# A change to a kernel

A Trainium2 kernel in Tile. Each change is traced through the code before it is run; then its result is given, and at the end why.

## The inputs

From the reference program:

~~~python
D_MODEL = 1024
BATCH = 1
SEQ = 256
DEPTH = 2
MIX_WIDTH = D_MODEL
GDN_HEADS = 4
GDN_HEAD_DIM = 128
GDN_WIDTH = GDN_HEADS * GDN_HEAD_DIM
GDN_CONV = 4
GDN_CHUNK = 64
NSA_HEADS = 8
NSA_KV_HEADS = 2
NSA_HEAD_DIM = 64
NSA_WIDTH = NSA_HEADS * NSA_HEAD_DIM
NSA_KV_WIDTH = NSA_KV_HEADS * NSA_HEAD_DIM
CMP_LEN = 32
CMP_STRIDE = 16
CMP_HIDDEN = 2 * NSA_HEAD_DIM
SEL_BLOCK = 64
N_SELECT = 16
WINDOW = 512
Q_BLOCK = 128
ROPE_THETA = 500000.0
ROT_DIM = NSA_HEAD_DIM // 4
D_FF = 2816
N_ADA = 9
NORM_EPS = 1e-6
IN_SIZES = (3 * GDN_WIDTH, GDN_WIDTH, GDN_HEADS, GDN_HEADS,
            NSA_WIDTH, NSA_KV_WIDTH, NSA_KV_WIDTH, NSA_KV_WIDTH,
            NSA_KV_WIDTH, NSA_KV_WIDTH, NSA_KV_WIDTH, 3 * NSA_HEADS)
IN_WIDTH = sum(IN_SIZES)
kernel_name = "hybrid_gdn_nsa_macaron_adaln"
~~~

The reference program's inputs, by name, type and shape:

~~~text
x: float32 [1, 256, 1024]
c: float32 [1, 1024]
positions: int32 [1, 256]
ada_w: float32 [2, 1024, 9216]
ada_b: float32 [2, 9216]
norm_g: float32 [2, 3, 1024]
ffn_w_in: float32 [2, 2, 1024, 5632]
ffn_w_out: float32 [2, 2, 2816, 1024]
mix_w_in: float32 [2, 1024, 3360]
gdn_conv_w: float32 [2, 4, 1536]
gdn_a_log: float32 [2, 4]
gdn_dt_bias: float32 [2, 4]
gdn_norm_g: float32 [2, 128]
cmp_pe_k: float32 [2, 32, 64]
cmp_w1_k: float32 [2, 2048, 128]
cmp_w2_k: float32 [2, 128, 64]
cmp_pe_v: float32 [2, 32, 64]
cmp_w1_v: float32 [2, 2048, 128]
cmp_w2_v: float32 [2, 128, 64]
nsa_norm_g: float32 [2, 64]
mix_w_out: float32 [2, 1024, 1024]
final_norm_g: float32 [1024]
~~~

## The kernel

This version passes the check below. Parts that the changes do not touch are left out, as marked.

~~~python
from contextlib import ExitStack
import concourse.bass as bass
import concourse.tile as tile
from concourse import mybir
from concourse._compat import with_exitstack
F32 = mybir.dt.float32
F32R = mybir.dt.float32r
BF16 = mybir.dt.bfloat16
I32 = mybir.dt.int32
U8 = mybir.dt.uint8
AF = mybir.ActivationFunctionType
OP = mybir.AluOpType
# ... lines 13 to 15 left out
T = 256
DEPTH = 2
KT = 8
DFF = 2816
NF = 22
# ... lines 21 to 48 left out
def kernel_body(ctx: ExitStack, tc: tile.TileContext, A: dict, out: bass.AP, dbg=None):
    nc = tc.nc
    V, S, G, PE = nc.vector, nc.scalar, nc.gpsimd, nc.tensor
    dbg = dbg or {}
    cst = ctx.enter_context(tc.tile_pool(name="cst", bufs=1))
    wp = ctx.enter_context(tc.tile_pool(name="wp", bufs=1))
    work = ctx.enter_context(tc.tile_pool(name="work", bufs=1))
    hpool = work
    ps = ctx.enter_context(tc.tile_pool(name="ps", bufs=1, space=PSUM))
    def fr(ap):
        return ap.bitcast(F32)
# ... lines 60 to 62 left out
    def acc():
        return ps.tile([128, 512], F32, tag="acc", name="acc", bufs=4)
    def sm():
        return ps.tile([128, 512], F32, tag="sm", name="sm", bufs=4)
# ... lines 67 to 74 left out
    nc.sync.dma_start(early[80:128], dram("norm_g", 0, [[128, 48], [1, 128]]))
    ident = CC[:, C_ID:C_ID + 128]
    U1 = CC[:, C_U:C_U + 128]
    W1 = CC[:, C_W:C_W + 128]
# ... lines 79 to 84 stand in the diff
        items.append(("a", (l, p), None, None))
    def full(raw, shape, pat):
        n = 1
        for s in shape:
            n *= s
        v = raw[:, :n]
        return v.rearrange(f"p ({pat}) -> p {pat}", **dict(zip(pat.split(), shape)))
    def ffn_in_items(l, i):
        for u in range(11):
            def dma(raw, u=u):
                r = full(raw, (8, 2, 256), "k s c")
# ... lines 96 to 98 left out
                            nc.sync.dma_start(r[:, :, s, j * 128:(j + 1) * 128],
                                              dram("ffn_w_in", s * DFF + j * 128, [[2 * DFF, 128], [128 * 2 * DFF, 8], [1, 128]]))
                    return
# ... lines 102 to 109 stand in the diff
            for kh in range(2):
                def dma(raw, u=u, kh=kh):
# ... lines 112 to 119 stand in the diff
            def dma(raw):
# ... lines 121 to 133 stand in the diff
        unit("z", 1536, 512, False)
        def dma(raw):
            r = full(raw, (2, 16, 128), "y k c")
            for y, nm in enumerate("kv"):
                nc.sync.dma_start(r[:, y], dram(f"cmp_w1_{nm}", l * 2048 * 128, [[128, 128], [128 * 128, 16], [1, 128]]))
        items.append(("c", ("cw", l), dma, None))
    def mix_out_items(l):
        for u in range(2):
            def dma(raw, u=u):
                r = full(raw, (8, 512), "k c")
                nc.sync.dma_start(r[:, 0:4], dram("mix_w_out", l * D * D + u * 512, [[D, 128], [128 * D, 4], [1, 512]]))
                for g in range(2):
# ... lines 146 to 153 stand in the diff
        order = []
        for l in range(DEPTH):
            for f in (lambda: ffn_in_items(l, 0), lambda: ffn_out_items(l, 0), lambda: mix_in_items(l),
# ... lines 157 to 165 left out
        for n, l, i, j in plan:
            for h in range(2):
                at.setdefault(n + h, []).append((l, 6 * i + 2 * j + h))
        for n, w in enumerate(ws):
            for p in at.pop(n, []):
                a_item(*p)
# ... lines 172 to 178 stand in the diff
            kind, name, dma, _ = items[st["dma"]]
            raw = wp.tile([128, 4096], F32, tag="raw", name="raw", bufs=RAWB)
            if kind != "a":
                dma(raw)
            else:
                l, p = name
                for h in range(2):
                    nc.sync.dma_start(full(raw, (8, 512), "k c")[:, 4 * h:4 * h + 4],
                                      dram("ada_w", l * D * 9 * D + h * 4 * 128 * 9 * D + p * 512,
                                           [[9 * D, 128], [128 * 9 * D, 4], [1, 512]]))
            st["raw"][st["dma"]] = raw
            st["dma"] += 1
    def produce():
        i, j = st["next"]
        issue_dma()
        kind, name, _, subs = items[i]
        if kind == "c":
            st["whole"] = (name, i, st["raw"][i])
            st["next"] = (i + 1, 0)
            return
        raw = st["raw"][i]
        if kind == "a":
            ada_piece(name, raw)
            j = 0
# ... lines 203 to 210 stand in the diff
            V.tensor_tensor(lw, src, fr(h), op=OP.subtract)
            st["made"].append(((name, j), h, lw))
            n = len(subs)
        if j + 1 < n:
            st["next"] = (i, j + 1)
        else:
            st["next"] = (i + 1, 0)
            del st["raw"][i]
            if "whole" not in st:
                st["done"] = i + 1
            issue_dma()
    def whole(name):
        while "whole" not in st:
            produce()
        assert st["whole"][0] == name
        return st["whole"][2]
    def whole_done():
        i = st.pop("whole")[1]
        st["done"] = st["next"][0]
        issue_dma()
    def more():
        i = st["next"][0]
        return i < len(items) and not ("whole" in st and i >= st["whole"][1] + RAWB)
    def take(name, j):
        while not st["made"]:
            produce()
        key, h, lw = st["made"].pop(0)
        assert key == (name, j), (key, name, j)
        while len(st["made"]) < SPB - 1 and more():
            produce()
        run_deferred()
        return h, lw
    def run_deferred():
        d, st["deferred"] = st["deferred"], []
        for n, f in d:
            if n <= 0:
                f()
            else:
                st["deferred"].append((n - 1, f))
    mod = [cst.tile([128, 72], F32, name=f"mod{l}") for l in range(DEPTH)]
# ... lines 251 to 254 left out
    convw = cst.tile([128, 128], F32, name="convw")
# ... lines 256 to 260 left out
    def late_vectors():
        r = work.tile([128, 2, 128], F32, tag="nsq", name="late", bufs=2)
        G.dma_start(r[0:8, 0], dram("final_norm_g", 0, [[128, 8], [1, 128]]))
        G.dma_start(r[8:10, 0], dram("gdn_norm_g", 0, [[128, 2], [1, 128]]))
        for g in range(2):
            G.dma_start(r[10:12, 0, g * 64:(g + 1) * 64], dram("nsa_norm_g", 0, [[64, 2], [1, 64]]))
        G.dma_start(r[12:44, 0], dram("cmp_pe_k", 0, [[128, 32], [1, 128]]))
        G.dma_start(r[44:116, 0], dram("ada_b", 9 * D, [[128, 72], [1, 128]]))
        G.dma_start(r[0:96, 1], dram("gdn_conv_w", 0, [[128, 96], [1, 128]]))
        G.dma_start(r[96:128, 1], dram("cmp_pe_v", 0, [[128, 32], [1, 128]]))
        q = sm()
        PE.transpose(q[:, 0:116], r[0:116, 0], ident[0:116, 0:116])
        PE.transpose(q[:, 128:256], r[:, 1], ident)
        V.tensor_copy(lcols, q[:, 0:116])
        V.tensor_copy(convw, q[:, 128:256])
# ... lines 276 to 279 left out
    def ada_piece(lp, raw):
        l, p = lp
        r = full(raw, (8, 512), "k c")
        if l == 0 and p < 2:
            q = acc()
            for k in range(8):
                PE.matmul(q[0:1, :], cond[:, k:k + 1], r[:, k], start=(k == 0), stop=(k == 7))
            row = wp.tile([1, 512], F32, tag="adt", name="row")
            S.activation(row, q[0:1, :], AF.Copy)
            q = acc()
            for j in range(4):
                PE.matmul(q[:, j:j + 1], row[0:1, j * 128:(j + 1) * 128], ones[0:1, 0:1], start=True, stop=True)
            V.tensor_add(mod[l][:, 4 * p:4 * p + 4], q[:, 0:4], adab[l][:, 4 * p:4 * p + 4])
            return
        a = wp.tile([128, 512], F32, tag="ada", name="ada", bufs=2)
        V.tensor_scalar(a, r[:, 0], cond[:, 0:1], None, op0=OP.mult)
        for k in range(1, 8):
            V.scalar_tensor_tensor(a, r[:, k], cond[:, k:k + 1], a, op0=OP.mult, op1=OP.add)
        tr = wp.tile([128, 512], F32, tag="adt", name="adt")
        V.transpose(tr, a)
        if p % 2 == 0:
            st["ar"] = wp.tile([128, 2, 16], F32, tag="adr", name="adr", bufs=2)
        V.tensor_reduce(st["ar"][:, p % 2], tr.rearrange("p (c i) -> p c i", i=32), axis=AX.X, op=OP.add)
        if p % 2 == 1:
            ar = st["ar"]
            def fin():
                q = sm()
# ... lines 307 to 313 stand in the diff
    half = cst.tile([128, 8], F32, name="half")
    V.memset(half, -0.5)
    halfp = cst.tile([128, 8], F32, name="halfp")
# ... lines 317 to 322 left out
    def load_x():
        xr = work.tile([128, 2, D], F32, tag="hl", name="xr")
        for b in range(2):
            nc.sync.dma_start(xr[:, b], dram("x", b * 128 * D, [[D, 128], [1, D]]))
        for kk in range(4):
            q = acc()
            for k in range(2):
                for b in range(2):
                    PE.transpose(q[:, k * 256 + b * 128:k * 256 + (b + 1) * 128],
                                 xr[:, b, (2 * kk + k) * 128:(2 * kk + k + 1) * 128], ident)
            S.activation(xT[:, 2 * kk:2 * kk + 2], q.rearrange("p (k t) -> p k t", k=2), AF.Copy)
    nst = {}
# ... lines 335 to 351 stand in the diff
        else:
            sq = work.tile([128, T], F32, tag="nsq", name="nsq", bufs=2)
            S.activation(sq, xT[:, m], AF.Square)
            if last:
                nst["sq"] = sq
            else:
                G.tensor_add(nst["S"], nst["S"], sq)
    def norm_cols():
        q = sm()
        for b in range(2):
            o = q[:, b * 128:(b + 1) * 128]
            PE.matmul(o, nst["S"][:, b * 128:(b + 1) * 128], ones, start=True, stop=False)
            PE.matmul(o, nst["sq"][:, b * 128:(b + 1) * 128], ones, start=False, stop=True)
        v = work.tile([128, 2], F32, tag="nv", name="nv", bufs=2)
        V.tensor_scalar(v, q[:, 0:256:128], 1.0 / D, EPS, op0=OP.mult, op1=OP.add)
        r = work.tile([128, 2], F32, tag="nr", name="nr", bufs=2)
        G.tensor_tensor(r, v, half[:, 0:2], op=OP.pow)
        return r
    def norm_rows():
        r = norm_cols()
        q = sm()
        for b in range(2):
            PE.matmul(q[:, b * 128:(b + 1) * 128], r[:, b:b + 1].to_broadcast([128, 128]), ident, start=True, stop=True)
        return q
    def norm_modulate(l, i):
        with tc.high_priority(offset=PRI):
# ... lines 378 to 451 stand in the diff
                    V.scalar_tensor_tensor(xT[:, m], qs[j][:, 0:256], gate[:, m:m + 1], xT[:, m], op0=OP.mult, op1=OP.add)
                    norm_add(m, m == KT - 1)
    CS = cst.tile([128, 2, 16], F32, name="CS")
    SN = cst.tile([128, 2, 16], F32, name="SN")
    gl = cst.tile([128, DEPTH, 2, 4], F32, name="gl")
    def mix_consts():
        for s in range(7):
            for a in range(2):
                V.tensor_scalar(LM[:, a, s], CC[:, C_LV:C_LV + 128], float((s + 1) * (1 - 2 * a)), None, op0=OP.is_equal)
        for l in range(DEPTH):
            G.dma_start(gl[:, l, 0], dram("gdn_a_log", l * 4, [[0, 128], [1, 4]]))
            G.dma_start(gl[:, l, 1], dram("gdn_dt_bias", l * 4, [[0, 128], [1, 4]]))
        pi = cst.tile([128, 2], I32, name="pi")
        G.dma_start(pi, dram("positions", 0, [[1, 128], [128, 2]]))
        V.tensor_copy(identb, ident)
        V.tensor_scalar(mask_kq, W1, NEG, None, op0=OP.mult)
        up = work.tile([128, 128], F32, tag="nsq", name="up", bufs=2)
        V.tensor_sub(up, U1, ident)
        V.tensor_scalar(mask_qk, up, NEG, None, op0=OP.mult)
        V.tensor_copy(cmask, CC[:, C_CM:C_CM + 128].rearrange("p (b c) -> p b c", b=2))
        pf = cst.tile([128, 2], F32, name="pf")
        V.tensor_copy(pf, pi)
        ang = cst.tile([128, 2, 16], F32, name="ang")
        inv = CC[:, C_INV:C_INV + 8]
        for b in range(2):
            V.tensor_scalar(ang[:, b, 0:8], inv, pf[:, b:b + 1], None, op0=OP.mult)
            V.tensor_copy(ang[:, b, 8:16], ang[:, b, 0:8])
        n = cst.tile([128, 2, 16], F32, name="angn")
        big = 12582912.0
        V.tensor_scalar(n, ang, 0.15915494309189535, None, op0=OP.mult)
        V.tensor_scalar(n[:, :, 8:16], n[:, :, 8:16], 0.25, None, op0=OP.add)
        V.tensor_scalar(n, n, big, None, op0=OP.add)
        V.tensor_scalar(n, n, big, None, op0=OP.subtract)
        import numpy as np
        c1 = 6.28125
        c2 = float(np.float32(int((2 * np.pi - c1) * 2 ** 18) / 2 ** 18))
        c3 = float(np.float32(2 * np.pi - c1 - c2))
        for c in (c1, c2, c3):
            V.scalar_tensor_tensor(ang, n, -c, ang, op0=OP.mult, op1=OP.add)
        V.tensor_scalar(ang[:, :, 8:16], ang[:, :, 8:16], float(np.float32(np.pi / 2)), None, op0=OP.add)
        lim = 3.1415925
        V.tensor_scalar(ang, ang, lim, -lim, op0=OP.min, op1=OP.max)
        sc = cst.tile([128, 2, 16], F32, name="sc")
        S.activation(sc, ang, AF.Sin)
        for b in range(2):
            for h in range(2):
                V.tensor_copy(CS[:, b, 8 * h:8 * h + 8], sc[:, b, 8:16])
# ... lines 499 to 504 stand in the diff
        mix_out(l, *y)
    def mix_body(l, hh, hl, work):
        outer = hpool
        M = {}
# ... lines 509 to 516 left out
        G.memset(vp, 0.0)
        qkv = work.tile([128, 12, T], F32, tag="qkv", name="qkv")
        sz = work.tile([128, 4, T], F32, tag="sz", name="sz")
        def ytiles():
# ... lines 521 to 550 stand in the diff
                S.activation(qn[:, b, 0:4, 0], qs[b][:, 8:264].rearrange("p (r d) -> p r d", r=4), AF.Copy)
# ... lines 552 to 571 stand in the diff
            for b in range(2):
                S.activation(qn[:, b, 3, 1], qs[b][:, 0:64], AF.Copy)
                S.activation(kn[:, b, 0:3].rearrange("p a g d -> p (a g d)"), qs[b][:, 64:448], AF.Copy)
            yield
            qs = nat("n2", 408)
            for b in range(2):
                for g in range(2):
                    V.tensor_copy(vp[:, b, 0, g, g * 64:(g + 1) * 64], qs[b][:, g * 64:(g + 1) * 64])
                    V.tensor_copy(vp[:, b, 1, g, g * 64:(g + 1) * 64], qs[b][:, 256 + g * 64:256 + (g + 1) * 64])
                S.activation(kn[:, b, 3].rearrange("p g d -> p (g d)"), qs[b][:, 128:256], AF.Copy)
                V.tensor_copy(gr[:, b].rearrange("p h c -> p (h c)"), qs[b][:, 384:408])
            M["nat"] = True
            yield
            for j in range(2):
                q = proj_t("z", j)
                S.activation(sz[:, 2 * j:2 * j + 2], q.rearrange("p (h t) -> p h t", h=2), AF.Silu)
                V.tensor_scalar(sz[:, 2 * j:2 * j + 2], sz[:, 2 * j:2 * j + 2], lcols[:, 8 + l:9 + l], None, op0=OP.mult)
                yield
            M["z"] = True
# ... lines 591 to 594 left out
        def beta_g():
            e = small("e1")
            S.activation(e, ba[:, :, 0:4], AF.Exp, scale=-1.0)
            V.tensor_scalar(e, e, 1.0, None, op0=OP.add)
# ... lines 599 to 601 left out
            xa = small("xa")
            V.tensor_tensor(xa, ba[:, :, 4:8], gl[:, l, 1][:, None, :].to_broadcast([128, 2, 4]), op=OP.add)
            ab = small("ab")
            V.scalar_tensor_tensor(ab, xa, -1.0, xa, op0=OP.mult, op1=OP.max)
# ... lines 606 to 615 left out
            for k in range(7, 0, -1):
                V.scalar_tensor_tensor(p, p, 1.0 / (2 * k + 1), s2, op0=OP.add, op1=OP.mult)
            V.scalar_tensor_tensor(p, p, 1.0, s, op0=OP.add, op1=OP.mult)
            V.tensor_scalar(p, p, 2.0, None, op0=OP.mult)
            V.scalar_tensor_tensor(p, xa, 0.0, p, op0=OP.max, op1=OP.add)
            V.scalar_tensor_tensor(gg, p, -1.0, nea[:, None, :].to_broadcast([128, 2, 4]), op0=OP.mult, op1=OP.mult)
        def bc(ap, n):
            return ap[:, :, None].to_broadcast([ap.shape[0], ap.shape[1], n])
        def gdn():
            while not M.get("qkv"):
                yield "wait"
            qT, kT, vT = qkv[:, 0:4], qkv[:, 4:8], qkv[:, 8:12]
            def sums(src, o):
                sq = work.tile([128, 4, T], F32, tag="gm", name="sq")
                S.activation(sq, src, AF.Square)
                for b in range(2):
                    q = sm()
                    for h in range(4):
                        PE.matmul(q[:, h * 128:(h + 1) * 128], sq[:, h, b * 128:(b + 1) * 128], ones, start=True, stop=True)
                    V.tensor_scalar(o[:, b], q[:, 0:512:128], EPS, None, op0=OP.add)
            ss = small("ss")
            sums(kT, ss)
            yield
# ... lines 639 to 642 left out
            G.tensor_tensor(rt.rearrange("p b h -> p (b h)"), ss.rearrange("p b h -> p (b h)"), halfp, op=OP.pow)
            qst = small("qst")
            sums(qT, qst)
            V.tensor_scalar(qst, qst, 128 * EPS, None, op0=OP.mult)
            yield
# ... lines 648 to 654 stand in the diff
                if c == 1:
                    PE.matmul(q, W1, bc(gg[:, 0], 128), start=True, stop=False)
                    PE.matmul(q, ones, gm[:, 1], start=False, stop=True)
                else:
                    PE.matmul(q, W1, gm[:, c // 2], start=True, stop=False)
                    PE.matmul(q, identb, mk, start=False, stop=True)
# ... lines 661 to 667 stand in the diff
                for q, src in ((q1, kT), (q2, qT)):
                    PE.matmul(q[:, 0:256], kT[:, h, 0:128], src[:, h], start=True, stop=True)
                    PE.matmul(q[:, 256:384], kT[:, h, 128:256], src[:, h, 128:256], start=True, stop=True)
                for b in range(2):
                    V.scalar_tensor_tensor(NT[:, b, h], q1[:, 256 * b:256 * b + 128], wneg[:, b, h:h + 1], dec[:, h, 2 * b],
                                           op0=OP.mult, op1=OP.mult)
# ... lines 674 to 680 stand in the diff
                    PE.transpose(q[:, h * 128:(h + 1) * 128], vT[:, h, b * 128:(b + 1) * 128], ident)
                V.tensor_tensor(vs[:, b], q.rearrange("p (h t) -> p h t", h=4), bc(rt[:, b], 128), op=OP.mult)
                yield
            TVP = work.tile([128, 3, 2, 4, 128], F32, tag="qkv", name="TVP")
            Tt, Vt, Pt = TVP[:, 0], TVP[:, 1], TVP[:, 2]
            def lm(a, s):
                return LM[:, a, s][:, None, :].to_broadcast([128, 4, 128])
            for b in range(2):
                G.tensor_copy(Vt[:, b], ident[:, None, :].to_broadcast([128, 4, 128]))
                V.copy_predicated(Vt[:, b], lm(1, 0), NT[:, b])
            for b in range(2):
                q = sm()
                for h in range(4):
                    PE.transpose(q[:, h * 128:(h + 1) * 128], Vt[:, b, h], ident)
                S.activation(Tt[:, b], q.rearrange("p (h t) -> p h t", h=4), AF.Copy)
            yield
            for s in range(1, 7):
                pt = [None, None]
                for b in range(2):
                    q = sm()
# ... lines 701 to 703 left out
                    S.activation(pt[b], q.rearrange("p (h t) -> p h t", h=4), AF.Copy)
                    yield
                for b in range(2):
                    qv = sm()
                    for h in range(4):
                        PE.matmul(qv[:, h * 128:(h + 1) * 128], pt[b][:, h], Vt[:, b, h], start=True, stop=True)
                    if s < 6:
                        qt = sm()
# ... lines 712 to 733 left out
            while not M.get("z"):
                yield "wait"
# ... lines 736 to 756 left out
            for hp in range(2):
                q = sm()
                for c in range(2):
                    for b in range(2):
                        o = c * 256 + b * 128
                        PE.matmul(q[:, o:o + 128], rs[:, b, 2 * hp + c:2 * hp + c + 1].to_broadcast([128, 128]), ident,
                                  start=True, stop=True)
                y = sz[:, 2 * hp:2 * hp + 2]
                yh, yl = ytiles()
                V.tensor_tensor(y, y, q.rearrange("p (h t) -> p h t", h=2), op=OP.mult)
                S.activation(yh[:, 2 * hp:2 * hp + 2], y, AF.Copy)
                V.tensor_tensor(yl[:, 2 * hp:2 * hp + 2], y, fr(yh[:, 2 * hp:2 * hp + 2]), op=OP.subtract)
                show(f"ygdn{l}{hp}", y)
                yield
        def nsa():
            while not M.get("nat"):
                yield "wait"
            ge = work.tile([128, 2, 8, 3], F32, tag="ge", name="ge")
            S.activation(ge, gr, AF.Exp, scale=-1.0)
            V.tensor_scalar(ge, ge, 1.0, None, op0=OP.add)
# ... lines 777 to 779 left out
            def rope(x, nh, b):
                c = CS[:, b][:, None, :].to_broadcast([128, nh, 16])
                s1 = SN[:, b, 0:8][:, None, :].to_broadcast([128, nh, 8])
                s2 = SN[:, b, 8:16][:, None, :].to_broadcast([128, nh, 8])
# ... lines 784 to 787 left out
                V.tensor_tensor(x[:, :, 0:16], a, d, op=OP.add)
            for b in range(2):
                rope(qn[:, b].rearrange("p r g d -> p (r g) d"), 8, b)
# ... lines 791 to 797 stand in the diff
                    for b in range(2):
                        o = c * 256 + b * 128
                        PE.transpose(q[:, o:o + 128], qn[:, b, 2 * rp + c].rearrange("p g d -> p (g d)"), ident)
                V.tensor_copy(qT[:, 2 * rp:2 * rp + 2], q.rearrange("p (r t) -> p r t", r=2))
            KB = work.tile([128, 2, 2, T], F32, tag="KB", name="KB")
            G.memset(KB, 0.0)
            q = acc()
# ... lines 805 to 808 left out
            for g in range(2):
                S.activation(KB[g * 64:(g + 1) * 64, :, g], q[g * 64:(g + 1) * 64].rearrange("p (y t) -> p y t", y=2), AF.Copy)
            yield
            hid = {}
            w1 = full(whole(("cw", l)), (2, 16, 128), "y k c")
            for kind, pe in ((0, r_pe_k(l)), (1, r_pe_v(l))):
                q = acc()
# ... lines 816 to 818 left out
                for g in range(2):
                    for par in range(2):
                        S.activation(a[par * 64:(par + 1) * 64, g], q[g * 64:(g + 1) * 64, par:256:2], AF.Copy)
                blk = work.tile([128, 16, 2, 32], F32, tag="blk", name="blk")
                G.memset(blk, 0.0)
                for g in range(2):
                    src = a[:, g]
                    src = bass.AP(tensor=src.tensor, offset=src.offset, ap=[list(src.ap[0]), [1, 16], [8, 15]])
                    V.tensor_tensor(blk[:, :, g, 0:15], src, pe[:, :, None].to_broadcast([128, 16, 15]), op=OP.add)
                yield
                q = acc()
# ... lines 830 to 852 left out
            scale = 0.125
            ptT = work.tile([128, 2, 512], F32, tag="blk", name="ptT")
            npt = 0
            while not M.get("z"):
                yield "wait"
            yh, yl = ytiles()
            for b in range(2):
# ... lines 860 to 884 left out
                O = ps.tile([128, 512], F32, tag="sm", name="O", bufs=4)
                PE.matmul(O, VC, pct, start=True, stop=False, skip_group_check=True)
                yield
                for r in range(4):
                    banks = [[(0, 0), (1, 0)]] if b == 0 else [[(0, 0), (0, 1)], [(1, 0), (1, 1)]]
                    for bi, parts in enumerate(banks):
                        q = acc()
                        p = work.tile([128, 512], F32, tag="p", name="p", bufs=2)
                        if b == 0:
                            PE.matmul(q, qT[:, r, t], KB[:, :, :, 0:128], start=True, stop=False)
                            mo = q.rearrange("p (x k) -> p x k", x=4)
                            PE.matmul(mo, identb, mask_qk[:, None, :].to_broadcast([128, 4, 128]), start=False, stop=True)
                            ng, w = 4, 128
                        else:
                            PE.matmul(q, qT[:, r, t], KB[:, bi], start=True, stop=False)
                            mo = q.rearrange("p (g k) -> p g k", g=2)[:, :, 128:256]
# ... lines 901 to 924 left out
                        for x in range(4):
# ... lines 926 to 929 left out
                            last = r == 3 and bi == len(banks) - 1 and x == 3
                            PE.matmul(O[:, r * 128:(r + 1) * 128], vp[:, kt, y, g], pt[:, x * 128:(x + 1) * 128], start=False, stop=last,
                                      skip_group_check=True)
                        yield
# ... lines 934 to 936 left out
                S.activation(ov, O, AF.Copy, scale=lcols[:, 10 + l:11 + l])
                q = acc()
                for r in range(4):
                    PE.matmul(q[:, r * 128:(r + 1) * 128], osq[:, r * 128:(r + 1) * 128], BO, start=True, stop=True)
                st_ = work.tile([128, 4, 2], F32, tag="nst", name="nst")
                V.tensor_scalar(st_, q.rearrange("p (r c) -> p r c", r=4)[:, :, 0:2], 1.0 / 64, EPS, op0=OP.mult, op1=OP.add)
                rs = work.tile([128, 8], F32, tag="nrs", name="nrs")
                G.tensor_tensor(rs, st_.rearrange("p r g -> p (r g)"), half, op=OP.pow)
                yield
                rb = work.tile([128, 4, 2, 64], F32, tag="kn", name="nrb")
                V.tensor_copy(rb.rearrange("p r g d -> p (r g) d"), bc(rs, 64))
                q = acc()
                for r in range(4):
                    PE.matmul(q[:, r * 128:(r + 1) * 128], rb[:, r].rearrange("p g d -> p (g d)"), ident, start=True, stop=True)
                V.tensor_tensor(ov, ov, q, op=OP.mult)
                ovv = ov.rearrange("p (r t) -> p r t", r=4)
                S.activation(yh[:, 4:8, t], ovv, AF.Copy)
                V.tensor_tensor(yl[:, 4:8, t], ovv, fr(yh[:, 4:8, t]), op=OP.subtract)
                show(f"ynsa{l}{b}", ov)
                yield
        gens = [main(), gdn(), nsa()]
        while gens:
# ... lines 959 to 962 left out
                    gens.remove(g)
        return M["y"]
    def mix_out(l, yh, yl):
# ... lines 966 to 981 stand in the diff
    def r_pe_v(l):
        return convw[:, 96 + 16 * l:112 + 16 * l]
    early_vectors()
# ... lines 985 to 987 left out
    nst["S"] = work.tile([128, T], F32, tag="nS", name="nS")
    for m in range(KT):
        norm_sq(m, m == KT - 1)
    nst["rb"] = norm_rows()
    while st["next"][0] < 2:
        produce()
    run_deferred()
    run_deferred()
    norm_begin(0, 0)
    for m in range(KT):
        norm_xa(m)
# ... lines 999 to 1008 stand in the diff
        ffn(l, 1)
        show(f"x{l}2", xT)
    for kk in range(4):
        q = acc()
        for b in range(2):
            for k in range(2):
                PE.transpose(q[:, b * 256 + k * 128:b * 256 + (k + 1) * 128],
                             nst["xa"][:, 2 * kk + k, b * 128:(b + 1) * 128], ident)
        nst[kk] = q
    r = norm_cols()
    for b in range(2):
        o = work.tile([128, D], F32, tag="hh" if b else "hl", name="of")
        for kk in range(4):
            S.activation(o[:, kk * 256:(kk + 1) * 256], nst[kk][:, b * 256:(b + 1) * 256], AF.Copy, scale=r[:, b:b + 1])
# ... lines 1023 to 1026 left out
def kernel(**inputs):
# ... lines 1028 to 1039 left out
    o = nc.dram_tensor("out_0_dram", (1, T, D), _mybir.dt.from_np(_np.dtype("float32")), kind="ExternalOutput").ap()
# ... lines 1041 to 1044 left out
~~~

## The check

Each version is built for the chip and then run in the instruction-level simulator with its race detector on. The run must end, and the outputs must be finite and agree with the reference within bounds. A version can fail by a data race, a semaphore race, a deadlock, NaN or inf, wrong values, a read of memory that it has not written, or a refusal by the build. The simulator fills memory that was never written with NaN and refuses most reads of bytes that still belong to an earlier tile. Tile gives a tile its slot at its first write; tiles of one tag take their slots in the order in which the code first writes them, while other ready work may be reordered; a deadlock over slots is found when the kernel is built.

## Change 1, to the kernel above

~~~diff
--- before.py
+++ after.py
@@ -79,6 +79,7 @@
     sel = CC[:, C_SEL:C_SEL + 32]
     BO = CC[:, C_BO:C_BO + 128]
     items = []
+    FO_CUT = ((0, 4), (4, 8), (8, 11))
     def w_item(name, dma, subs):
         items.append(("w", name, dma, subs))
     def a_item(l, p):
@@ -102,8 +103,9 @@
                 for s in range(2):
                     nc.sync.dma_start(r[:, :, s, :], dram("ffn_w_in", (l * 2 + i) * D * 2 * DFF + s * DFF + u * 256,
                                                 [[2 * DFF, 128], [128 * 2 * DFF, 8], [1, 256]]))
-            subs = [(lambda raw, j=j: full(raw, (8, 2, 256), "k s c")[:, :, :, j * 128:(j + 1) * 128], (8, 2, 128), "k s c")
-                    for j in range(2)]
+            order = [(j, h) for j in range(2) for h in range(2)] if u else [(j, h) for h in range(2) for j in range(2)]
+            subs = [(lambda raw, j=j, h=h: full(raw, (8, 2, 256), "k s c")[:, 4 * h:4 * h + 4, :, j * 128:(j + 1) * 128],
+                     (4, 2, 128), "k s c") for j, h in order]
             w_item(("fi", l, i, u), dma, subs)
     def ffn_out_items(l, i):
         for u in range(4):
@@ -112,8 +114,8 @@
                     r = full(raw, (11, 256), "k c")
                     nc.sync.dma_start(r, dram("ffn_w_out", (l * 2 + i) * DFF * D + kh * 11 * 128 * D + u * 256,
                                               [[D, 128], [128 * D, 11], [1, 256]]))
-                subs = [(lambda raw, j=j: full(raw, (11, 256), "k c")[:, :, j * 128:(j + 1) * 128], (11, 128), "k c")
-                        for j in range(2)]
+                subs = [(lambda raw, a=a, b=b: full(raw, (11, 256), "k c")[:, a:b], (b - a, 256), "k c")
+                        for a, b in FO_CUT]
                 w_item(("fo", l, i, u, kh), dma, subs)
     def mix_in_items(l):
         def unit(tag, c0, n, by_k):
@@ -121,13 +123,15 @@
                 nc.sync.dma_start(full(raw, (8, n), "k c"), dram("mix_w_in", l * D * INW + c0,
                                                          [[INW, 128], [128 * INW, 8], [1, n]]))
             if by_k:
-                subs = [(lambda raw, j=j: full(raw, (8, n), "k c")[:, 4 * j:4 * j + 4, :], (4, n), "k c") for j in range(2)]
+                subs = [(lambda raw, j=j: full(raw, (8, n), "k c")[:, 2 * j:2 * j + 2, :], (2, n), "k c") for j in range(4)]
             else:
-                subs = [(lambda raw, j=j: full(raw, (8, n), "k c")[:, :, j * n // 2:(j + 1) * n // 2], (8, n // 2), "k c")
-                        for j in range(2)]
+                order = [(j, h) for h in range(2) for j in range(2)] if tag == "qkv0" else [(j, h) for j in range(2) for h in range(2)]
+                subs = [(lambda raw, j=j, h=h: full(raw, (8, n), "k c")[:, 4 * h:4 * h + 4, j * n // 2:(j + 1) * n // 2],
+                         (4, n // 2), "k c") for j, h in order]
             w_item((tag, l), dma, subs)
+        unit("qkv0", 0, 512, False)
         unit("n0", 2048, 456, True)
-        for u in range(3):
+        for u in range(1, 3):
             unit(f"qkv{u}", 512 * u, 512, False)
         unit("n1", 2048 + 456, 448, True)
         unit("n2", 2048 + 904, 408, True)
@@ -146,8 +150,8 @@
                     nc.sync.dma_start(r[g * 64:(g + 1) * 64, 4:8],
                                       dram("mix_w_out", l * D * D + (512 + g * 256) * D + u * 512,
                                            [[D, 64], [64 * D, 4], [1, 512]]))
-            subs = [(lambda raw, j=j: full(raw, (8, 512), "k c")[:, :, j * 256:(j + 1) * 256], (8, 256), "k c")
-                    for j in range(2)]
+            subs = [(lambda raw, j=j, h=h: full(raw, (8, 512), "k c")[:, 4 * h:4 * h + 4, j * 256:(j + 1) * 256], (4, 256), "k c")
+                    for j in range(2) for h in range(2)]
             w_item(("mo", l, u), dma, subs)
     def build_items():
         nonlocal items
@@ -172,7 +176,7 @@
             items.append(w)
         assert not at
     build_items()
-    RAWB, SPB, PRI = 3, 2, 600
+    RAWB, SPB, PRI = 3, 4, 600
     st = {"dma": 0, "done": 0, "raw": {}, "made": [], "next": (0, 0), "deferred": []}
     def issue_dma(most=RAWB):
         while st["dma"] < len(items) and st["dma"] < st["done"] + most:
@@ -203,8 +207,8 @@
             n = 1
         else:
             view, shape, pat = subs[j]
-            hi = wp.tile([128, 2048], F32R, tag="hi", name="hi", bufs=SPB)
-            lo = wp.tile([128, 2048], F32R, tag="lo", name="lo", bufs=SPB)
+            hi = wp.tile([128, 1024], F32R, tag="hi", name="hi", bufs=SPB)
+            lo = wp.tile([128, 1024], F32R, tag="lo", name="lo", bufs=SPB)
             h, lw = full(hi, shape, pat), full(lo, shape, pat)
             src = view(raw)
             S.activation(h, src, AF.Copy)
@@ -307,7 +311,7 @@
                 for j in range(4):
                     PE.matmul(q[32 * j:32 * j + 32, 0:8], sel, ar.rearrange("p a c -> p (a c)")[:, j::4], start=True, stop=True)
                 V.tensor_add(mod[l][:, 4 * p - 4:4 * p + 4], q[:, 0:8], adab[l][:, 4 * p - 4:4 * p + 4])
-            st["deferred"].append((1, fin))
+            st["deferred"].append((3, fin))
     xT = cst.tile([128, KT, T], F32, name="xT")
     ones = cst.tile([128, 128], F32, name="ones")
     V.memset(ones, 1.0)
@@ -335,17 +339,30 @@
     def norm_begin(l, i):
         if "S" not in nst:
             nst["S"] = work.tile([128, T], F32, tag="nS", name="nS")
-        nst["xa"] = work.tile([128, KT, T], F32, tag="xa", name="xa")
         if l < DEPTH:
             nst["am"] = work.tile([128, 8], F32, tag="am", name="am", bufs=2)
             V.scalar_tensor_tensor(nst["am"], mod[l][:, i * 24 + 8:i * 24 + 16], 1.0, norm_g(l, i), op0=OP.add, op1=OP.mult)
+            nst["xh"] = work.tile([128, KT, T + 2], F32R, tag="xh", name="xh")
+            nst["xl"] = work.tile([128, KT, T + 2], F32R, tag="xl", name="xl")
         else:
             nst["am"] = fin_g
+            nst["xa"] = work.tile([128, KT, T], F32, tag="xh", name="xa")
+    def norm_shift(l, i):
+        sh = mod[l][:, i * 24:i * 24 + 8][:, :, None].to_broadcast([128, 8, 2])
+        xh, xl = nst["xh"][:, :, T:T + 2], nst["xl"][:, :, T:T + 2]
+        S.activation(xh, sh, AF.Copy)
+        V.tensor_tensor(xl, sh, fr(xh), op=OP.subtract)
     def norm_add(m, last=False):
         norm_sq(m, last)
         norm_xa(m)
     def norm_xa(m):
-        S.activation(nst["xa"][:, m], xT[:, m], AF.Copy, scale=nst["am"][:, m:m + 1])
+        am = nst["am"][:, m:m + 1]
+        if "xa" in nst:
+            S.activation(nst["xa"][:, m], xT[:, m], AF.Copy, scale=am)
+        else:
+            xh = nst["xh"][:, m, 0:T]
+            S.activation(xh, xT[:, m], AF.Copy, scale=am)
+            V.scalar_tensor_tensor(nst["xl"][:, m, 0:T], xT[:, m], am, fr(xh), op0=OP.mult, op1=OP.subtract)
     def norm_sq(m, last=False):
         if m == 0:
             S.activation(nst["S"], xT[:, 0], AF.Square)
@@ -378,74 +395,90 @@
             sh = mod[l][:, i * 24:i * 24 + 8]
             q = nst.pop("rb", None) or norm_rows()
             nst.pop("S")
+            rb = work.tile([128, T], F32, tag="rb", name="rb")
+            S.activation(rb, q[:, 0:T], AF.Copy)
             hh = work.tile([128, KT, T], F32R, tag="hh", name="hh")
             hl = work.tile([128, KT, T], F32R, tag="hl", name="hl")
-            xa = nst["xa"]
+            am = nst["am"]
             for k in range(KT):
                 t = work.tile([128, T], F32, tag="nsq", name="nt", bufs=2)
-                V.tensor_tensor(t, xa[:, k], q[:, 0:256], op=OP.mult)
+                V.scalar_tensor_tensor(t, xT[:, k], am[:, k:k + 1], rb, op0=OP.mult, op1=OP.mult)
                 S.activation(hh[:, k], t, AF.Identity, bias=sh[:, k:k + 1])
                 V.scalar_tensor_tensor(hl[:, k], t, sh[:, k:k + 1], fr(hh[:, k]), op0=OP.add, op1=OP.subtract)
+        nst["rbs"] = rb
         return hh, hl
+    def early_mm(o, wh, wl, k):
+        n = T + 2
+        xh, xl = nst["xh"][:, k], nst["xl"][:, k]
+        PE.matmul(o[:, 0:n], wh, xh, start=k == 0, stop=False)
+        PE.matmul(o[:, 0:n], wl, xh, start=False, stop=False)
+        PE.matmul(o[:, 0:n], wh, xl, start=False, stop=k == KT - 1)
     def split_mm(o, wh, wl, xh, xl, first, last):
-        PE.matmul(o, wh, xh, start=first, stop=False)
-        PE.matmul(o, wh, xl, start=False, stop=False)
-        PE.matmul(o, wl, xh, start=False, stop=last)
-    def fast_mm(o, wh, wl, xh, xl, first, last):
         PE.matmul(o, wh, xh, start=first, stop=False, skip_group_check=True)
-        PE.matmul(o, wl, xh, start=False, stop=False, skip_group_check=True)
-        PE.matmul(o, wh, xl, start=False, stop=last, skip_group_check=True)
-    def ffn_act(work, f, q, ah, al):
+        PE.matmul(o, wh, xl, start=False, stop=False, skip_group_check=True)
+        PE.matmul(o, wl, xh, start=False, stop=last, skip_group_check=True)
+    def ffn_act(work, f, g, bias, up, ah, al):
         sg = work.tile([128, T], F32, tag="sg", name="sg", bufs=2)
-        S.activation(sg, q[:, 0:256], AF.Silu)
         av = work.tile([128, T], F32, tag="av", name="av", bufs=2)
-        V.tensor_tensor(av, sg, q[:, 256:512], op=OP.mult)
+        if bias is None:
+            S.activation(sg, g, AF.Silu)
+            V.tensor_tensor(av, sg, up, op=OP.mult)
+        else:
+            S.activation(sg, g, AF.Silu, bias=bias[:, 0:1])
+            V.scalar_tensor_tensor(av, up, bias[:, 1:2], sg, op0=OP.add, op1=OP.mult)
         S.activation(ah[:, f], av, AF.Copy)
         V.tensor_tensor(al[:, f], av, fr(ah[:, f]), op=OP.subtract)
-    def ffn(l, i):
+    def ffn(l, i, between=None):
+        norm_shift(l, 2 * i)
         hh, hl = norm_modulate(l, 2 * i)
         with tc.tile_pool(name="ffp", bufs=1) as fp:
-            ffn_body(l, i, hh, hl, fp)
-    def ffn_body(l, i, hh, hl, work):
+            ffn_body(l, i, hh, hl, fp, between)
+    def ffn_body(l, i, hh, hl, work, between):
         n = 2 * i
         nxt = (l, 1) if i == 0 else (l + 1, 0)
         ah = work.tile([128, NF, T], F32R, tag="ah", name="ah")
         al = work.tile([128, NF, T], F32R, tag="al", name="al")
-        subs = [(u, j) for u in range(11) for j in range(2)]
-        first = []
-        for u, j in subs:
-                w = take(("fi", l, i, u), j)
-                q = acc()
-                f = 2 * u + j
-                if f < 2:
-                    first.append((q, w))
-                    if f == 0:
-                        continue
-                    for k in range(KT):
-                        for qq, (wh, wl) in first:
-                            for s in range(2):
-                                fast_mm(qq[:, s * 256:(s + 1) * 256], wh[:, k, s], wl[:, k, s], hh[:, k], hl[:, k],
-                                        k == 0 and s == 0, k == KT - 1 and s == 1)
-                    for ff in range(2):
-                        ffn_act(work, ff, first[ff][0], ah, al)
-                    continue
-                wh, wl = w
+        qs = [[acc(), sm()] for _ in range(2)]
+        for h in range(2):
+            for j in range(2):
+                wh, wl = take(("fi", l, i, 0), 2 * h + j)
+                for k in range(4):
+                    for s in range(2):
+                        early_mm(qs[j][s], wh[:, k, s], wl[:, k, s], 4 * h + k)
+        rb = nst.pop("rbs")
+        for j in range(2):
+            bias = work.tile([128, 2], F32, tag="fb", name="fb", bufs=2)
+            gu = work.tile([128, 2, T], F32, tag="gu", name="gu", bufs=2)
+            for s in range(2):
+                V.tensor_copy(bias[:, s:s + 1], qs[j][s][:, T:T + 1])
+                V.tensor_tensor(gu[:, s], qs[j][s][:, 0:T], rb, op=OP.mult)
+            ffn_act(work, j, gu[:, 0], bias, gu[:, 1], ah, al)
+        for f in range(2, NF):
+            if between and f in between:
+                between[f]()
+            u, j = f // 2, f % 2
+            q = acc()
+            for h in range(2):
+                wh, wl = take(("fi", l, i, u), 2 * j + h)
                 for s in range(2):
                     o = q[:, s * 256:(s + 1) * 256]
-                    for k in range(KT):
-                        split_mm(o, wh[:, k, s], wl[:, k, s], hh[:, k], hl[:, k], k == 0, k == KT - 1)
-                ffn_act(work, f, q, ah, al)
+                    for k in range(4):
+                        split_mm(o, wh[:, k, s], wl[:, k, s], hh[:, 4 * h + k], hl[:, 4 * h + k],
+                                 h == 0 and s == 0 and k == 0, h == 1 and s == 1 and k == 3)
+            ffn_act(work, f, q[:, 0:256], None, q[:, 256:512], ah, al)
         gate = work.tile([128, 8], F32, tag="gate", name="gate", bufs=2)
         V.tensor_scalar(gate, mod[l][:, n * 24 + 16:n * 24 + 24], 0.5, None, op0=OP.mult)
         norm_begin(*nxt)
         for u in range(4):
             qs = [acc(), acc()]
             for kh in range(2):
-                for j in range(2):
-                    wh, wl = take(("fo", l, i, u, kh), j)
-                    for k in range(11):
-                        f = kh * 11 + k
-                        split_mm(qs[j][:, 0:256], wh[:, k], wl[:, k], ah[:, f], al[:, f], f == 0, f == NF - 1)
+                for c, (a, b) in enumerate(FO_CUT):
+                    wh, wl = take(("fo", l, i, u, kh), c)
+                    for j in range(2):
+                        cs = slice(j * 128, (j + 1) * 128)
+                        for k in range(a, b):
+                            f = kh * 11 + k
+                            split_mm(qs[j][:, 0:256], wh[:, k - a, cs], wl[:, k - a, cs], ah[:, f], al[:, f], f == 0, f == NF - 1)
             with tc.high_priority(offset=PRI):
                 for j in range(2):
                     m = 2 * u + j
@@ -499,6 +532,7 @@
             V.tensor_scalar(SN[:, b, 0:8], sc[:, b, 0:8], -1.0, None, op0=OP.mult)
             V.tensor_copy(SN[:, b, 8:16], sc[:, b, 0:8])
     def token_mix(l):
+        norm_shift(l, 1)
         hh, hl = norm_modulate(l, 1)
         with tc.tile_pool(name="mxp", bufs=1) as mp:
             y = mix_body(l, hh, hl, mp)
@@ -521,30 +555,62 @@
             if "y" not in M:
                 M["y"] = (outer.tile([128, KT, T], F32R, tag="hh", name="yh"), outer.tile([128, KT, T], F32R, tag="hl", name="yl"))
             return M["y"]
+        def shared():
+            if "sh" not in M:
+                M["sh"] = outer.tile([128, 16, 128], F32, tag="xl", name="vq")
+            return M["sh"]
         def nat(tag, n):
             qs = [acc(), acc()]
-            for j in range(2):
+            for j in range(4):
                 wh, wl = take((tag, l), j)
-                for k in range(4):
+                for k in range(2):
                     for b in range(2):
                         t = slice(b * 128, (b + 1) * 128)
-                        split_mm_nat(qs[b][:, :n], hh[:, 4 * j + k, t], hl[:, 4 * j + k, t], wh[:, k], wl[:, k],
-                                     j == 0 and k == 0, j == 1 and k == 3)
+                        kk = 2 * j + k
+                        split_mm_nat(qs[b][:, :n], hh[:, kk, t], hl[:, kk, t], wh[:, k], wl[:, k], kk == 0, kk == KT - 1)
             return qs
         def split_mm_nat(o, xh, xl, wh, wl, first, last):
             PE.matmul(o, xh, wh, start=first, stop=False)
             PE.matmul(o, xh, wl, start=False, stop=False)
             PE.matmul(o, xl, wh, start=False, stop=last)
         def proj_t(tag, j):
-            wh, wl = take((tag, l), j)
             q = acc()
-            for c in range(2):
-                o = q[:, c * 256:(c + 1) * 256]
-                for k in range(KT):
-                    cs = slice(c * 128, (c + 1) * 128)
-                    split_mm(o, wh[:, k, cs], wl[:, k, cs], hh[:, k], hl[:, k], k == 0, k == KT - 1)
+            for h in range(2):
+                wh, wl = take((tag, l), 2 * j + h)
+                for c in range(2):
+                    o = q[:, c * 256:(c + 1) * 256]
+                    for k in range(4):
+                        cs = slice(c * 128, (c + 1) * 128)
+                        split_mm(o, wh[:, k, cs], wl[:, k, cs], hh[:, 4 * h + k], hl[:, 4 * h + k],
+                                 h == 0 and c == 0 and k == 0, h == 1 and c == 1 and k == 3)
             return q
+        def conv(m, fill):
+            cx = work.tile([128, T + 3], F32, tag="cx", name="cx", bufs=2)
+            G.memset(cx[:, 0:3], 0.0)
+            fill(cx[:, 3:])
+            y = qkv[:, m]
+            w = lambda k: convw[:, l * 48 + k * 12 + m:l * 48 + k * 12 + m + 1]
+            V.tensor_scalar(y, cx[:, 0:T], w(0), None, op0=OP.mult)
+            for k in range(1, 4):
+                V.scalar_tensor_tensor(y, cx[:, k:k + T], w(k), y, op0=OP.mult, op1=OP.add)
+            S.activation(y, y, AF.Silu)
         def main():
+            qs = [acc(), sm(), acc(), sm()]
+            for h in range(2):
+                for j in range(2):
+                    wh, wl = take(("qkv0", l), 2 * h + j)
+                    for k in range(4):
+                        for c in range(2):
+                            early_mm(qs[2 * j + c], wh[:, k, c * 128:(c + 1) * 128], wl[:, k, c * 128:(c + 1) * 128], 4 * h + k)
+            rb = nst.pop("rbs")
+            bias = work.tile([128, 4], F32, tag="pb", name="pb")
+            for m in range(4):
+                V.tensor_copy(bias[:, m:m + 1], qs[m][:, T:T + 1])
+                def fill(o, m=m):
+                    V.tensor_tensor(o, qs[m][:, 0:T], rb, op=OP.mult)
+                    S.activation(o, o, AF.Identity, bias=bias[:, m:m + 1])
+                conv(m, fill)
+            yield
             qs = nat("n0", 456)
             for b in range(2):
                 V.tensor_copy(ba[:, b], qs[b][:, 0:8])
@@ -552,20 +618,11 @@
                 S.activation(qn[:, b, 0:3, 1], qs[b][:, 264:456].rearrange("p (r d) -> p r d", r=3), AF.Copy)
             beta_g()
             yield
-            for u in range(3):
+            for u in range(1, 3):
                 for j in range(2):
                     q = proj_t(f"qkv{u}", j)
                     for c in range(2):
-                        m = 4 * u + 2 * j + c
-                        cx = work.tile([128, T + 3], F32, tag="cx", name="cx", bufs=2)
-                        G.memset(cx[:, 0:3], 0.0)
-                        S.activation(cx[:, 3:], q[:, c * 256:(c + 1) * 256], AF.Copy)
-                        y = qkv[:, m]
-                        w = lambda k: convw[:, l * 48 + k * 12 + m:l * 48 + k * 12 + m + 1]
-                        V.tensor_scalar(y, cx[:, 0:T], w(0), None, op0=OP.mult)
-                        for k in range(1, 4):
-                            V.scalar_tensor_tensor(y, cx[:, k:k + T], w(k), y, op0=OP.mult, op1=OP.add)
-                        S.activation(y, y, AF.Silu)
+                        conv(4 * u + 2 * j + c, lambda o: S.activation(o, q[:, c * 256:(c + 1) * 256], AF.Copy))
                     yield
             M["qkv"] = True
             qs = nat("n1", 448)
@@ -648,7 +705,8 @@
             gm = work.tile([128, 2, 4, 128], F32, tag="gm", name="gm")
             for b in range(2):
                 V.tensor_tensor(gm[:, b], U1[:, None, :].to_broadcast([128, 4, 128]), bc(gg[:, b], 128), op=OP.mult)
-            dec = work.tile([128, 4, 3, 128], F32, tag="dec", name="dec")
+            late = outer.tile([128, 16, 128], F32, tag="xh", name="dm")
+            dec = late[:, 0:12].rearrange("p (h c) t -> p h c t", h=4)
             mk = mask_kq[:, None, :].to_broadcast([128, 4, 128])
             for c in range(3):
                 q = sm()
@@ -661,7 +719,7 @@
                 S.activation(dec[:, :, c], q.rearrange("p (h t) -> p h t", h=4), AF.Exp)
                 yield
             NT = work.tile([128, 2, 4, 128], F32, tag="NT", name="NT")
-            MT = work.tile([128, 4, 128], F32, tag="MT", name="MT")
+            MT = late[:, 12:16]
             AT = dec.rearrange("p h c t -> p h (c t)")
             for h in range(4):
                 q1, q2 = sm(), sm()
@@ -674,7 +732,7 @@
                 V.tensor_tensor(MT[:, h], q1[:, 128:256], dec[:, h, 1], op=OP.mult)
                 V.tensor_tensor(AT[:, h], AT[:, h], q2[:, 0:384], op=OP.mult)
                 yield
-            vs = work.tile([128, 2, 4, 128], F32, tag="vs", name="vs")
+            vs = shared()[:, 0:8].rearrange("p (b h) t -> p b h t", b=2)
             for b in range(2):
                 q = sm()
                 for h in range(4):
@@ -791,7 +849,7 @@
                 rope(kn[:, b, 2:4].rearrange("p a g d -> p (a g) d"), 4, b)
                 rope(kn[:, b, 0], 2, b)
             yield
-            qT = work.tile([128, 4, T], F32, tag="qT", name="qT")
+            qT = shared()[:, 8:16].rearrange("p (r b) t -> p r (b t)", r=4)
             for rp in range(2):
                 q = acc()
                 for c in range(2):
@@ -966,16 +1024,19 @@
         norm_begin(l, 2)
         for u in range(2):
             for j in range(2):
-                wh, wl = take(("mo", l, u), j)
                 q = acc()
+                for h in range(2):
+                    wh, wl = take(("mo", l, u), 2 * j + h)
+                    for c in range(2):
+                        cs = slice(c * 128, (c + 1) * 128)
+                        for k in range(4):
+                            split_mm(q[:, c * 256:(c + 1) * 256], wh[:, k, cs], wl[:, k, cs], yh[:, 4 * h + k], yl[:, 4 * h + k],
+                                     h == 0 and c == 0 and k == 0, h == 1 and c == 1 and k == 3)
                 for c in range(2):
                     m = 4 * u + 2 * j + c
-                    o = q[:, c * 256:(c + 1) * 256]
-                    cs = slice(c * 128, (c + 1) * 128)
-                    for k in range(KT):
-                        split_mm(o, wh[:, k, cs], wl[:, k, cs], yh[:, k], yl[:, k], k == 0, k == KT - 1)
                     with tc.high_priority(offset=PRI):
-                        V.scalar_tensor_tensor(xT[:, m], o, mod[l][:, 24 + 16 + m:24 + 17 + m], xT[:, m], op0=OP.mult, op1=OP.add)
+                        V.scalar_tensor_tensor(xT[:, m], q[:, c * 256:(c + 1) * 256], mod[l][:, 24 + 16 + m:24 + 17 + m], xT[:, m],
+                                               op0=OP.mult, op1=OP.add)
                         norm_add(m, m == KT - 1)
     def r_pe_k(l):
         return lcols[:, 12 + 16 * l:28 + 16 * l]
@@ -999,10 +1060,7 @@
     while st["next"][0] < 4:
         produce()
     for l in range(DEPTH):
-        ffn(l, 0)
-        if l == 0:
-            late_vectors()
-            mix_consts()
+        ffn(l, 0, {12: late_vectors, 14: mix_consts} if l == 0 else None)
         show(f"x{l}0", xT)
         token_mix(l)
         show(f"x{l}1", xT)
~~~

### Trace

1. Hunks in order.
- `FO_CUT`: three k ranges, 0-4, 4-8, 8-11.
- `fi`, `fo`, `mix_in` and `mo` subs: pieces of at most 1024 elements; `qkv0` moves ahead of `n0`.
- `SPB` 2 to 4; `hi`/`lo` go from 2048 to 1024 columns, with `bufs=SPB`.
- `st["deferred"].append((1, fin))` becomes `(3, fin)`.
- `norm_begin`, `norm_shift`, `norm_xa`: split tiles `xh`/`xl` of [128, 8, 258] F32R; `xa` only for the final norm, in tag `xh`.
- `norm_modulate`: `rb` is copied to SBUF, and `t` comes from `xT`, `am`, `rb`.
- `early_mm`, `split_mm`, `ffn_act`, `ffn_body`: PSUM tags `acc` and `sm`, new tiles `fb` and `gu`.
- `mix_body`: `shared()` in tag `xl`, `late` in tag `xh`, `conv`, early `qkv0`.
- `mix_out`: halved pieces.
- Last hunk: `late_vectors` and `mix_consts` run inside `ffn(0, 0)` at f = 12 and f = 14.

2. Piece sizes against the 1024-column `hi`/`lo`. `fi`: 4*2*128 = 1024. `fo`: 4*256 = 1024, last 3*256 = 768. `n0`: 2*456 = 912. `qkv`: 4*256 = 1024. `mo`: 4*256 = 1024. All fit. Bytes per pool tag: 4 slots of 4096 B against 2 of 8192 B, unchanged.

3. Piece order against the takes. `fi` u = 0 has order (h outer, j inner), so index 2h+j gives (j, h); the body takes `2 * h + j` with h outer. For u >= 1 the order is j outer, and the body takes `2 * j + h`. `qkv0` is h outer in both places. `fo` takes c = 0, 1, 2. `unit("qkv0")` stands before `n0`, as `main` takes it. `take` asserts the key, and all of them match.

4. Slots of `hi`/`lo`. `take` pops one piece, then produces while `len(st["made"]) < SPB - 1`, that is up to 3. One in use plus 3 made is 4 = `bufs`. The next take's refill writes a fourth later tile, which waits for the first piece's matmuls; those are already in the code before it. No cycle.

5. PSUM groups. In `ffn_body` with f = 2, the only start is h=0, s=0, k=0. Its `first_mm` clears the whole 2 KiB bank's bits, as the Trainium skill's PSUM page states, so the s=1 half, at columns 256-511, finds clear bits and overwrites first, then adds. That is one start per bank. In `early_mm` each of the four tiles is its own bank of 258 of 512 columns, with start at k=0. Columns 256-257 receive W times the shift. Correct.

6. PSUM slots. `qs` in `ffn_body` holds 2 `acc` and 2 `sm`; `main` holds the same. A `fin` run inside a `take` needs one more `sm` of 4, leaving one free. `nst["rb"]` is popped, and its readers, now one copy to `rb`, are coded earlier. No wait closes on itself.

7. New operands. `V.tensor_tensor(gu[:, s], qs[j][s][:, 0:T], rb, ...)` has one PSUM input. `V.scalar_tensor_tensor(av, up, bias[:, 1:2], sg, ...)` is SBUF only. GpSimd gets no PSUM operand. These are legal.

8. Reused tags. `late` takes `xh` and `shared()` takes `xl` during the mix. The readers of the old `xh`/`xl` are the `early_mm` calls, coded in `main` before its first `yield`. `gdn` waits for `M["qkv"]` and `nsa` for `M["nat"]`, so both tiles are first written after those matmuls. `norm_begin(l, 2)` in `mix_out` then takes the tags again after `mix_body` returns. `vs` is planes 0-7 and `qT` planes 8-15 of the same tile, so they are disjoint. This closes.

9. The deferred count. `run_deferred` runs `f` only if `n <= 0`, else stores `(n - 1, f)`. With n = 1: the first call stores 0, the second runs it, so two calls. With n = 3: calls store 2, 1, 0, and the fourth runs it. In the steady state each item now gives twice as many takes, and each take calls `run_deferred` once, which explains the 3. Question: is every caller doubled?

10. The start-up caller is not inside `take`. The printed lines are `while st["next"][0] < 2: produce()`, `run_deferred()`, `run_deferred()`, `norm_begin(0, 0)`. `produce` itself does not call `run_deferred`. The two calls are unchanged by the diff.

11. Which pieces are waited for there? `norm_begin(0, 0)` reads `mod[0][:, 8:16]` in `V.scalar_tensor_tensor(nst["am"], mod[l][:, i * 24 + 8:i * 24 + 16], ...)`. Columns 8:16 are pieces p = 2 and p = 3. The direct path is only for `l == 0 and p < 2`, which covers columns 0:8. Pieces 2 and 3 go by the `ada` path: p = 2 makes `st["ar"]`, p = 3 fills its second half and defers `fin`, and `fin` at p = 3 writes columns `4 * p - 4:4 * p + 4` = 8:16.

12. The item order at the start lies in left-out lines (157 to 165). The passing kernel fixes it: columns 8:16 must be written by the time `norm_begin(0, 0)` reads them, and the loop guarantees just items 0 and 1, so those are pieces 2 and 3. The two `run_deferred()` calls, exactly what a count of 1 needs, agree. Pieces 0 and 1 then fit the later `while st["next"][0] < 4: produce()`. Lines 985 to 987 are also left out; no printed line there or elsewhere hints at further flushing.

13. Run by hand after the change. Item 0 (p = 2): reduction into `ar[:, 0]`. Item 1 (p = 3): reduction into `ar[:, 1]`, append (3, fin). First `run_deferred`: (2, fin). Second: (1, fin). `fin` has emitted nothing. `norm_begin(0, 0)` now emits the read of `mod[0][:, 8:16]`, and no earlier instruction writes those columns. The next run of the queue is in the first `take`, inside `ffn_body`; `fin` is emitted in the second, long after `norm_xa` has used `am`.

14. Could ordering rescue it? Tile derives dependencies from code order, so the later write by `fin` is only a write after the read. `mod` is a `cst` tile with `bufs=1` and no printed memset. Lines 251 to 254 are left out, but a memset to zero there would still give a wrong scale, hence wrong values. Without it, the bytes are unwritten and hold NaN.

15. Another place: `norm_shift(0, 0)` reads columns 0:8, written by the direct pieces 0 and 1 before `ffn(0, 0)`. That closes. `late_vectors` at f = 12 still precedes `token_mix`'s reads of `convw` and `lcols`. Whether a layer-1 `fin` reads `adab[1]` earlier rests on the left-out plan and is not judged.

16. Weighing: the first fault met is the read of `mod[0][:, 8:16]` at `norm_begin(0, 0)`, on every schedule, since the writer is coded afterwards. The expected report is a read of never-written memory. NaN on the way is the second reading, and wrong values the third, if an unseen line fills `mod`. The other hunks traced close.

Verdict before the run: it reads memory that it has not written, or goes out of bounds (chance of passing: 5 in 100).

### Result

The version read memory that it had not written, or went out of bounds.

~~~text
RuntimeError: Attempt to read data for sbuf tensor mod0_73 (id: 8) accessed memory that's uninitialized
~~~

## Trying a fix

Steps 9 to 14 found this: `mod0_73` is the tile `mod[0]`, read in `norm_begin(0, 0)` while `fin` still waits at count 1. The start-up needs calls until the queue is empty, which keeps `(3, fin)` and its spacing in the takes.

~~~diff
--- before.py
+++ after.py
@@ -1053,6 +1053,6 @@
     while st["next"][0] < 2:
         produce()
-    run_deferred()
-    run_deferred()
+    while st["deferred"]:
+        run_deferred()
     norm_begin(0, 0)
     for m in range(KT):
~~~

The loop ends after four calls, so `fin` writes columns 8:16 before `norm_begin(0, 0)` reads them, with one `sm` tile as before. Inside the takes, 3 matches the lookahead `SPB - 1`: `fin` still falls at the first take of the following weight item, as with 1 and `SPB` 2. The risk is a second fault in the split tiles or shared slots, hidden because the run stopped early; the traced hunks speak against it. Chance of passing: 86 in 100.

The patched version passed the check.

The run passes, so it confirms that draining the queue before `norm_begin(0, 0)` is enough; the patched version was not run on a chip. The patch cures the fault and gives up no part of the change: `(3, fin)` stays. The other hunks passed together, and none was tested alone. No other printed place shows the same slip.

## Why change 1 failed

Dependencies follow code order, so a writer coded after a read cannot feed it. In the passing kernel the count of 1 matched the two calls at start-up, and that match alone put `fin` ahead of the read. A chip would be harmed too (not run): by code order the read takes whatever SBUF held, and `am` scales every `xT` column from it.

The trace in hindsight. Steps 9 to 13 decided it. The result settles step 14's doubt about a fill in the left-out lines: the bytes were unwritten. Step 12 rested on left-out lines for the item order; the message and the patched version's pass fit that order but do not show it.

Step 9 is false in "each item now gives twice as many takes": the `fo` items go from two pieces to the three of `FO_CUT`, while the other weight items go from two to four. So that doubling does not explain the 3; the count equals the lookahead `SPB - 1` before and after the change. Step 8 names only the `early_mm` calls as readers of the old `xh`/`xl`, but `norm_xa` and `norm_shift` read `fr(xh)` too; those reads are coded earlier still. The verdict rests on neither point. Step 13 holds: the first `take` finds count 1 and stores 0, and the second finds 0 and runs `fin`. The trace named no second fault; its open point about a layer-1 `fin` and `adab[1]` is met by the patched version, which passes.

To carry over. When a change raises the delay count of deferred work, count the flush calls at every place that relies on it, start-up code outside the steady loop included, before the first read of what the deferred function writes.
